# Two-layer attention trunk with dense FFN and top-two mixture of experts

A Trainium2 kernel in raw Bass, and a series of changes to it. Each change is traced through the code, then its result is given.

The kernel runs two attention layers, a dense FFN after the first and a routed mixture of experts after the second, on 256 tokens held as two tiles of 128. Weights arrive by DMA in units of up to 2048 columns in six `raw` slots; the scalar engine cuts each unit into `whi`, the vector engine forms `wlo`, and the tensor engine sums three products per tile in `ps`. The experts run as jobs of up to 128 gathered tokens: the first is unrolled, the middle ones sit in a `Fori` loop, and the last is unrolled again. Each job gathers tokens through `pick`, computes seven steps, and scatters the gated result back into `h` one job later. Counting semaphores such as `lo_ready`, `units_done`, `tlo_ready` and `ylo_ready` order the engines.

## The inputs

The reference program's inputs, by name, type and shape:

~~~text
x: float32 [1, 256, 1024]
mem: float32 [1, 256, 1024]
rel_bias_table: float32 [32, 12]
mem_norm: float32 [1024]
norm_mix: float32 [2, 1024]
norm_ffn: float32 [2, 1024]
final_norm: float32 [1024]
swa_w_in: float32 [1, 1024, 1408]
swa_sinks: float32 [1, 12]
swa_w_mem_kv: float32 [1, 1024, 512]
swa_w_out: float32 [1, 1024, 1024]
dil_w_in: float32 [1, 1024, 2560]
dil_w_mem_kv: float32 [1, 1024, 512]
dil_w_out: float32 [1, 512, 1024]
ffn_gate: float32 [1, 1024, 3584]
ffn_up: float32 [1, 1024, 3584]
ffn_down: float32 [1, 3584, 1024]
router: float32 [1, 1024, 8]
moe_gate: float32 [1, 8, 1024, 3584]
moe_up: float32 [1, 8, 1024, 3584]
moe_down: float32 [1, 8, 3584, 1024]
~~~

## The kernel

This version passes the check below. Parts that the changes do not touch are left out, as marked.

~~~python
from contextlib import ExitStack
import numpy as np
import concourse.bass as bass
from concourse import mybir
F32 = mybir.dt.float32
F32R = mybir.dt.float32r
I32 = mybir.dt.int32
ACT = mybir.ActivationFunctionType
ALU = mybir.AluOpType
AX = mybir.AxisListType
P = 128
D = 1024
SEQ = 256
TILES = SEQ // P
KT = D // P
DFF = 3584
FCH = 512
STEPS = DFF // FCH
FT = FCH // P
NE = 8
HD = 64
NH = 12
MH = 4
ITEMS = NH + MH
NEG = -1e30
LOWEST = -3e38
EPS = 1e-5
RAW = 6
CUT = 3
UNIT = 2048
SWA_IN = 1408
DIL_IN = 2560
MAX_OVER = (2 * SEQ) // (P + 1)
JOBS = NE + MAX_OVER
COLS = JOBS + 1
RLEN = 3 * P
CHUNKS = (
# ... lines 38 to 43 left out
FFN_UNITS = STEPS * 6
# ... lines 45 to 53 left out
C_SI, C_SO, C_DI, C_DO = 2, 5, 7, 12
ACT_EV = [sum(CHUNKS[i][0] not in ("so", "do") for i in range(c + 1)) for c in range(len(CHUNKS))]
DVE_EV = [sum(2 if CHUNKS[i][0] in ("so", "do") else 1 for i in range(c + 1)) for c in range(len(CHUNKS))]
TR_BANKS = [4, 4, 4, 4, 4, 2, 4]
TR0 = [sum(TR_BANKS[:i]) for i in range(len(TR_BANKS) + 1)]
T_MEM, T_MIX0, T_CAT0, T_FFN0, T_MIX1, T_CAT1, T_ROUTE = range(7)
XT_FREE = [0, FIRST[C_SI], FIRST[C_SO], FFN0, FIRST[C_DI], FIRST[C_DO]]
EV_MOE = TILES * STEPS
# ... lines 62 to 66 left out
def shape_constants():
# ... lines 68 to 85 left out
    return c, one
def wait(eng, sem, value):
    if not isinstance(value, int) or value > 0:
        eng.wait_ge(sem, value)
def free(ap, *dims):
    return bass.AP(ap.tensor, ap.offset, [list(ap.ap[0])] + [list(d) for d in dims])
def trunk(nc, x, mem, rel_bias_table, mem_norm, norm_mix, norm_ffn, final_norm, swa_w_in, swa_sinks,
# ... lines 93 to 103 left out
    bias_rows = [nc.dram_tensor(f"bias_rows_{i}", (NH, RLEN), F32, kind="Internal").ap() for i in range(2)]
    ctx = ExitStack()
    with ctx:
        def sb(name, shape, dt=F32, scope=ctx):
            return scope.enter_context(nc.sbuf_tensor(name, shape, dt))
        def sem(name):
            return ctx.enter_context(nc.semaphore(name))
# ... lines 111 to 158 left out
        ps = ctx.enter_context(nc.psum_tensor("ps", [P, 8, 512], F32))
        x_in, const_in, out_done = sem("x_in"), sem("const_in"), sem("out_done")
        mem_in = [sem("mem_in0"), sem("mem_in1")]
        onehot_in, table_in, sink_in, rw_in = sem("onehot_in"), sem("table_in"), sem("sink_in"), sem("rw_in")
        gain_in, x_gain_in = [sem("gain_in0"), sem("gain_in1")], sem("x_gain_in")
        raw_full = [sem(f"raw_full{i}") for i in range(RAW)]
        hi_ready, lo_ready, units_done = sem("hi_ready"), sem("lo_ready"), sem("units_done")
        table_one, rows_mm, rows_sb, rows_out, bias_in = (
            sem("table_one"), sem("rows_mm"), sem("rows_sb"), sem("rows_out"), sem("bias_in"))
        sq_done, std_done, rstd_done, hn_done = sem("sq_done"), sem("std_done"), sem("rstd_done"), sem("hn_done")
        tr_done, xhi_ready, xlo_ready = sem("tr_done"), sem("xhi_ready"), sem("xlo_ready")
        chunk_done, ev_act, ev_dve, y0_done = sem("chunk_done"), sem("ev_act"), sem("ev_dve"), sem("y0_done")
        qkT_done, qk_ready, s_done, nmr_done, nm_ready = (
            sem("qkT_done"), sem("qk_ready"), sem("s_done"), sem("nmr_done"), sem("nm_ready"))
        p_ready, pT_done, pT_ready, o_done, o_out = (
            sem("p_ready"), sem("pT_done"), sem("pT_ready"), sem("o_done"), sem("o_out"))
        fexp_in, fexp_out, cat_done = sem("fexp_in"), sem("fexp_out"), sem("cat_done")
        dve_chain = sem("dve_chain")
# ... lines 177 to 199 left out
        B_U, B_G, B_Y = (0, 1), (2, 3), ((4, 5), (6, 7))
        B_X, B_PUT, B_SC = (6, 7), 3, (1, 3, 6, 7)
        B_LG, B_RANK = (4, 6), 5
        def uses(c, rounds):
            return c // RAW + 1 + rounds
        def token_banks(op, t):
            n = TR_BANKS[op] // TILES
            return [(t * n + i, i) for i in range(n)]
        def part(x3, half, t):
            return x3[:, 4 * half:4 * half + 4, t * P:(t + 1) * P]
        def four(bank):
# ... lines 211 to 222 left out
        def _(sp):
            for t in range(TILES):
                sp.dma_start(hn[:, t, :], mem[0, t * P:(t + 1) * P, :]).then_inc(mem_in[t], 16)
            def load(c, rounds, src):
                wait(sp, lo_ready, c + RAW * rounds - RAW + 1)
                dst = raw[:, c % RAW, 0:span(c)].rearrange("p (k f) -> p k f", k=src.shape[-2])
                sp.dma_start(dst, src).then_inc(raw_full[c % RAW], 16)
            def load_chunks(lo, hi):
                for k in range(lo, hi):
# ... lines 232 to 249 left out
            load_chunks(C_DI, len(CHUNKS))
            def load_expert(job, e):
                for i in range(4):
                    load(MOE0 + i, STEPS * job, moe_in[i // 2][:, bass.ds(e, 1), i % 2 * 4:i % 2 * 4 + 4, 0:FCH])
# ... lines 254 to 305 left out
        def _(act):
            act.dma_start(mats[:, :], index_mats).then_inc(const_in, 16)
            nxt = [0]
            preloads = [0]
            def cut(c, rounds):
                act.wait_ge(raw_full[c % RAW], 16 * uses(c, rounds))
                wait(act, units_done, c + RAW * rounds - CUT + 1)
                act.activation(whi[:, c % CUT, 0:span(c)], raw[:, c % RAW, 0:span(c)], ACT.Copy).then_inc(hi_ready, 1)
            def cut_upto(n):
                while nxt[0] < n:
                    cut(nxt[0], 0)
                    nxt[0] += 1
# ... lines 318 to 321 left out
            def norm_root(k, t, src):
                scratch = h if k == 0 else hn
                act.activation(scratch[:, t, :], src[:, t, :], ACT.Square,
                               accum_out=ssq[:, 2 * k + t:2 * k + t + 1]).then_inc(sq_done, 1)
                act.wait_ge(sq_done, 2 * k + t + 1)
                act.activation(std[:, 2 * k + t:2 * k + t + 1], ssq[:, 2 * k + t:2 * k + t + 1], ACT.Sqrt, bias=eps,
                               scale=1.0 / D).then_inc(std_done, 1)
            def xT_hi(op, t):
                if (op, t) != (T_MIX0, 0):
                    wait(act, units_done, XT_FREE[op])
                for b, half in token_banks(op, t):
                    act.wait_ge(tr_done, TR0[op] + b + 1)
                    act.activation(part(xhi, half, t), four(b), ACT.Copy).then_inc(xhi_ready, 1)
            def chunk_out(c, dst):
                cut_upto(FIRST[c] + CHUNKS[c][2] // 4 + 2)
                act.wait_ge(chunk_done, c + 1)
                if c == C_SI + 1:
                    act.activation(*keys_twice(0), ACT.Copy)
                act.activation(dst, ps[:, 4 + 2 * (c % 2), 0:CHUNKS[c][1]], ACT.Copy).then_inc(ev_act, 1)
            def attention(layer):
                base = ITEMS * layer
                for n in range(ITEMS + 1):
                    if n < ITEMS and n % 2 == 0:
                        pair = (base + n) // 2
                        act.wait_ge(qkT_done, pair + 1)
                        wait(act, s_done, base + n - 2)
                        act.activation(qk[:, pair % 2, :], ps[:, 0, :], ACT.Copy).then_inc(qk_ready, 1)
                    if n >= 1:
                        i = n - 1
                        bank = 3 + (base + i) % 3
                        act.wait_ge(nm_ready, base + i + 1)
                        if i >= NH:
                            act.wait_ge(pT_done, base + i - 2)
                        w0 = P if i < NH else SEQ
                        for qb, (a, b) in enumerate([(0, w0), (w0, w0 + SEQ)]):
                            scores = probs[:, i % 3, a:b] if i < NH else ps[:, bank, a:b]
                            act.activation(probs[:, i % 3, a:b], scores, ACT.Exp,
                                           bias=sm[:, 32 + 16 * qb + i:33 + 16 * qb + i], scale=0.125,
                                           accum_out=sm[:, 64 + 16 * qb + i:65 + 16 * qb + i]).then_inc(p_ready, 1)
                    if n == ITEMS - 1:
                        act.wait_ge(fexp_in, layer + 1)
                        w = 2 * TILES * NH if layer == 0 else TILES * NH
                        act.activation(sm[:, 128:128 + w], sm[:, 128:128 + w], ACT.Exp).then_inc(fexp_out, 1)
# ... lines 365 to 367 left out
            def glu_thi(t, ev, unit):
                act.wait_ge(t_done, ev + 1)
                wait(act, units_done, unit)
                act.activation(thi[:, :, t * P:(t + 1) * P], ps[:, B_G[t], :].rearrange("p (k t) -> p k t", k=FT),
                               ACT.Copy).then_inc(thi_ready, 1)
            act.wait_ge(const_in, 16)
            preload(ACT.Sqrt)
            for t in range(TILES):
                act.wait_ge(mem_in[t], 16)
                norm_root(0, t, hn)
            act.dma_start(onehot[:, :, :], bias_onehot).then_inc(onehot_in, 16)
            act.dma_start(table[0:32, :], rel_bias_table).then_inc(table_in, 16)
            for t in range(TILES):
                xT_hi(T_MEM, t)
                cut_upto(t + 1)
            act.wait_ge(x_in, 16)
            for t in range(TILES):
                norm_root(1, t, h)
            chunk_out(0, memkv[:, 0, 0, :])
            act.wait_ge(chunk_done, 2)
            xT_hi(T_MIX0, 0)
            chunk_out(1, memkv[:, 1, 0, :])
            xT_hi(T_MIX0, 1)
            chunk_out(C_SI, proj[:, 0, 0:CHUNKS[C_SI][1]])
            act.wait_ge(rows_mm, 1)
            for g in range(4):
                n = NH if g == 0 else 4
                act.activation(rows[0:n, g, :], ps[0:n, g, 0:RLEN], ACT.Copy, scale=8.0).then_inc(rows_sb, 1)
            preload(ACT.Exp)
            for c in range(C_SI + 1, C_SO):
# ... lines 398 to 441 left out
            for t in range(TILES):
                act.wait_ge(ev_dve, DVE_EV[-1] - 2 + 2 * t)
                norm_root(4, t, h)
                for b, half in token_banks(T_ROUTE, t):
                    act.wait_ge(tr_done, TR0[T_ROUTE] + b + 1)
                    act.activation(part(xtf, half, t), four(b), ACT.Copy).then_inc(xtf_ready, 1)
                act.wait_ge(hn_done, 9 + t)
                act.activation(nhi[:, t, :], hn[:, t, :], ACT.Copy).then_inc(nhi_ready, 1)
            preload(ACT.Exp)
            cut_upto(MOE0 + 2)
# ... lines 452 to 455 left out
            def gather_hi(q):
                for b in range(2):
                    act.wait_ge(gx_done, 2 * q + b + 1)
                    act.activation(xhi[:, 4 * b:4 * b + 4, 0:P], four(B_X[b]), ACT.Copy).then_inc(gxhi, 1)
            def gather_put(q):
                act.wait_ge(put_done, q + 1)
                act.activation(put_next[:, :], ps[:, B_PUT, 0:SEQ], ACT.Copy).then_inc(put_out, 1)
                act.activation(gate_next[:, :], ps[:, B_PUT, SEQ:SEQ + 1], ACT.Copy).then_inc(put_out, 1)
            def y_hi(prev):
                act.wait_ge(units_done, prev * FFN_UNITS + FFN_UNITS + MOE0)
                for b in range(2):
                    act.activation(yhi[:, b * 512:(b + 1) * 512], ps[:, B_Y[0][b], :], ACT.Copy, scale=gate[:, 0:1])\
                        .then_inc(yhi_ready, 1)
            def expert(prev=None, final=False):
                first = prev is None
                job = 0 if first else prev + 1
                r = job * STEPS
                if first:
                    for i in range(3, 6):
                        cut(MOE0 + i, 0)
                    gather_put(0)
                else:
                    for i in range(2):
                        cut(MOE0 + i, r)
                    y_hi(prev)
                    for i in range(2, 6):
                        cut(MOE0 + i, r)
                glu_silu(0, r + EV_MOE, units_done, r * 6 + MOE0 + 4)
                if not first:
                    act.wait_ge(sc_done, 4 * prev + 4)
                act.wait_ge(put_out, 2 * job + 2)
                act.activation(put[:, :], put_next[:, :], ACT.Copy).then_inc(put_now, 1)
                act.activation(gate[:, :], gate_next[:, :], ACT.Copy).then_inc(put_now, 1)
                glu_thi(0, r + EV_MOE, r * 6 + MOE0 + 4)
                with act.Fori(1, STEPS) as s:
                    rs = s + job * STEPS
                    for i in range(4):
                        cut(MOE0 + i, rs)
                    glu_silu(0, rs + EV_MOE, units_done, rs * 6 + MOE0 + 2)
                    for i in range(2):
                        cut(MOE0 + 4 + i, rs)
                    glu_thi(0, rs + EV_MOE, rs * 6 + MOE0 + 4)
                if not final:
                    gather_hi(job + 1)
                    gather_put(job + 1)
# ... lines 501 to 513 left out
        def _(dve):
            nxt = [0]
            chain = [0]
            def link(ins):
                chain[0] += 1
                ins.then_inc(dve_chain, 1)
                dve.wait_ge(dve_chain, chain[0])
            def cut(c, rounds):
                dve.wait_ge(hi_ready, c + RAW * rounds + 1)
                n = span(c)
                dve.tensor_tensor(wlo[:, c % CUT, 0:n], raw[:, c % RAW, 0:n], whi[:, c % CUT, 0:n].bitcast(F32),
                                  ALU.subtract).then_inc(lo_ready, 1)
            def cut_upto(n):
                while nxt[0] < n:
                    cut(nxt[0], 0)
                    nxt[0] += 1
            def norm(k, t, src):
# ... lines 531 to 537 left out
                dve.scalar_tensor_tensor(hn[:, t, :], src[:, t, :], rstd[:, 2 * k + t:2 * k + t + 1],
                                         gain[:, k % 2, :], ALU.mult, ALU.mult).then_inc(hn_done, 1)
            def xT_lo(op, t):
                for b, half in token_banks(op, t):
                    dve.wait_ge(xhi_ready, TR0[op] + b + 1)
                    dve.tensor_tensor(part(xlo, half, t), four(b), part(xhi, half, t).bitcast(F32), ALU.subtract)\
                        .then_inc(xlo_ready, 1)
# ... lines 545 to 561 left out
            def attention(layer, factors, weights):
                base = ITEMS * layer
                for n in range(1, ITEMS + 3):
                    i = n - 1
                    if i < ITEMS:
                        dve.wait_ge(s_done, base + i + 1)
                        bank = 3 + (base + i) % 3
                        w0 = P if i < NH else SEQ
                        if i < NH:
                            wait(dve, pT_done, base + i - 2)
                            if i == 0:
                                dve.wait_ge(bias_in, 48 * (layer + 1))
                        for qb, (a, b) in enumerate([(0, w0), (w0, w0 + SEQ)]):
                            most = sm[:, 16 * qb + i:16 * qb + i + 1]
                            if i < NH:
                                last = dve.tensor_tensor_reduce(probs[:, i % 3, a:b], ps[:, bank, a:b],
                                                                bias[:, i, SEQ - (b - a):SEQ], 1.0, LOWEST,
                                                                ALU.add, ALU.max, most)
                            else:
                                last = dve.tensor_reduce(most, ps[:, bank, a:b], AX.X, ALU.max)
                            last.then_inc(nmr_done, 1)
                        dve.wait_ge(nmr_done, 2 * (base + i + 1))
                        dve.tensor_scalar(free(sm[:, 32 + i:33 + i], (16, 2)), free(sm[:, i:i + 1], (16, 2)), -0.125,
                                          None, ALU.mult).then_inc(nm_ready, 1)
                    i = n - 3
                    if 0 <= i < ITEMS:
                        dve.wait_ge(pT_done, base + i + 1)
                        wait(dve, o_done, base + i - 1)
                        w = 384 if i < NH else 512
                        dve.tensor_copy(probsT[:, i % 2, 0:w], ps[:, 1 + (base + i) % 2, 0:w]).then_inc(pT_ready, 1)
                    if n in (7, 11, 15):
                        g = (n - 7) // 4
                        dve.wait_ge(o_done, 4 * (4 * layer + g + 1))
                        dve.tensor_copy(oraw[:, :, 4 * g:4 * g + 4, :].rearrange("p q i d -> p q (i d)"),
                                        ps[:, 6 + g % 2, :].rearrange("p (q c) -> p q c", q=2)).then_inc(o_out, 1)
                    if n == ITEMS - 1:
                        factors()
                    if n == ITEMS + 1:
                        weights()
                link(dve.reciprocal(wts[:, :, NH:], den[:, :, NH:]))
# ... lines 602 to 607 left out
            def factors0():
# ... lines 609 to 615 left out
                dve.tensor_tensor(f, nm2, nm[:, :, 0:NH], ALU.subtract)
                dve.tensor_tensor(es, nm2, sink2, ALU.subtract).then_inc(fexp_in, 1)
            def weights0():
                f = sm[:, 128:152].rearrange("p (q i) -> p q i", q=2)
# ... lines 620 to 634 left out
            def weights1():
# ... lines 636 to 646 left out
                link(last)
            def glu_mul(t, ev):
                dve.wait_ge(silu_ready, ev + 1)
                dve.tensor_tensor(act_h[:, t, :], ps[:, B_U[t], :], silu[:, t, :], ALU.mult).then_inc(act_ready, 1)
            def glu_tlo(t, ev):
                dve.wait_ge(thi_ready, ev + 1)
                dve.tensor_tensor(tlo[:, :, t * P:(t + 1) * P], ps[:, B_G[t], :].rearrange("p (k t) -> p k t", k=FT),
                                  thi[:, :, t * P:(t + 1) * P].bitcast(F32), ALU.subtract).then_inc(tlo_ready, 1)
            dve.memset(table[32:33, :], 1.0).then_inc(table_one, 1)
            for t in range(TILES):
                norm(0, t, hn)
            for t in range(TILES):
                xT_lo(T_MEM, t)
                cut_upto(t + 1)
            for t in range(TILES):
                norm(1, t, h)
            chunk_out(0, memkv[:, 0, 1, :])
            xT_lo(T_MIX0, 0)
            chunk_out(1, memkv[:, 1, 1, :])
            xT_lo(T_MIX0, 1)
            for c in range(C_SI, C_SO):
                chunk_out(c, proj[:, 1, CHUNKS[c][3]:CHUNKS[c][3] + CHUNKS[c][1]])
# ... lines 669 to 764 left out
            dve.tensor_scalar(sel, rank, 2.0, None, ALU.is_lt).then_inc(rank_in, 1)
            dve.tensor_tensor(ex, l3, free(top, (1, 2), (0, NE)), ALU.subtract).then_inc(top_in, 1)
            n_lo(1)
            dve.wait_ge(rank_in, 1)
# ... lines 769 to 777 left out
            def combine_gates():
                dve.wait_ge(top_exp, 1)
                link(dve.tensor_tensor(ex, ex, sel.rearrange("p (t e) -> p t e", t=2), ALU.mult))
                link(dve.tensor_reduce(tot, ex, AX.X, ALU.add))
                link(dve.reciprocal(tot, tot))
                link(dve.tensor_tensor(comb[:, :, 0:NE], ex, free(tot, (1, 2), (0, NE)), ALU.mult))
                dve.tensor_scalar(over, rt[:, 576:584], float(P), None, ALU.is_gt).then_inc(comb_ready, 1)
            def table_of_jobs():
                dve.wait_ge(comb_ready, 1)
                om = rt[:, 400:464].rearrange("p (e f) -> p e f", e=NE)
                link(dve.tensor_tensor(om, free(over, (0, NE), (1, NE)), tri3, ALU.mult))
                link(dve.tensor_reduce(rt[:, 392:400], om, AX.X, ALU.add))
                oh = rt[:, 464:464 + NE * MAX_OVER]
                for o in range(MAX_OVER):
                    last = dve.scalar_tensor_tensor(oh[:, NE * o:NE * o + NE], rt[:, 392:400], float(o), over,
                                                    ALU.is_equal, ALU.mult)
                link(last)
                oh3 = oh.rearrange("p (o e) -> p o e", e=NE)
                both = free(oh[:, 0:1], (0, 2), (NE, MAX_OVER), (1, NE))
                n = NE * MAX_OVER
                place, gates = (free(rt[:, c:c + 1], (n, 2), (NE, MAX_OVER), (1, NE)) for c in (600, 600 + 2 * n))
                number = rt[:, 600 + 4 * n:600 + 5 * n].rearrange("p (o e) -> p o e", e=NE)
                dve.tensor_tensor(place, both, free(rt[:, 368:369], (NE, 2), (0, MAX_OVER), (1, NE)), ALU.mult)
                dve.tensor_tensor(gates, both, free(comb[:, 0, 0:1], (COLS, 2), (0, MAX_OVER), (1, NE)), ALU.mult)
                link(dve.tensor_tensor(number, oh3, free(expert_no, (0, MAX_OVER), (1, NE)), ALU.mult))
                red = rt[:, 560:560 + 2 * MAX_OVER].rearrange("p (t o) -> p t o", t=2)
                dve.tensor_reduce(red, place, AX.X, ALU.add)
                dve.tensor_reduce(comb[:, :, NE:JOBS], gates, AX.X, ALU.add)
                dve.tensor_reduce(rt[:, 570:570 + MAX_OVER], number, AX.X, ALU.add)
                link(dve.tensor_reduce(rt[:, 569:570], over, AX.X, ALU.add))
                dve.tensor_scalar(pos[:, :, NE:JOBS], red, -1.0 - P, None, ALU.add)
                link(dve.tensor_scalar(rt[:, 568:569], rt[:, 569:570], NE - 2.0, None, ALU.add))
                dve.tensor_copy(jobs_i[0:1, 0:2 + MAX_OVER], rt[0:1, 568:570 + MAX_OVER]).then_inc(table_ready, 1)
            def build_pick(q):
                wait(dve, put_done, q)
                for t in range(TILES):
                    dve.tensor_scalar(pick[:, t, :], iota, pos[:, t, bass.ds(q, 1)], None, ALU.is_equal)\
                        .then_inc(pick_ready, 1)
            def gather_lo(q):
                for b in range(2):
                    dve.wait_ge(gxhi, 2 * q + b + 1)
                    dve.tensor_tensor(xlo[:, 4 * b:4 * b + 4, 0:P], four(B_X[b]),
                                      xhi[:, 4 * b:4 * b + 4, 0:P].bitcast(F32), ALU.subtract).then_inc(gxlo, 1)
            def y_lo(prev):
                for b in range(2):
                    dve.wait_ge(yhi_ready, 2 * prev + 1 + b)
                    dve.scalar_tensor_tensor(ylo[:, b * 512:(b + 1) * 512], ps[:, B_Y[0][b], :], gate[:, 0:1],
                                             yhi[:, b * 512:(b + 1) * 512].bitcast(F32), ALU.mult, ALU.subtract)\
                        .then_inc(ylo_ready, 1)
            def add_scattered(prev):
                for n in range(4):
                    dve.wait_ge(sc_done, 4 * prev + 1 + n)
                    t, b = n // 2, n % 2
                    dve.tensor_tensor(h[:, t, b * 512:(b + 1) * 512], h[:, t, b * 512:(b + 1) * 512],
                                      ps[:, B_SC[n], :], ALU.add).then_inc(h_added, 1)
            def step(rs, last=False):
                for i in range(4):
                    cut(MOE0 + i, rs)
                glu_mul(0, rs + EV_MOE)
                cut(MOE0 + 4, rs)
                if last:
                    glu_tlo(0, rs + EV_MOE)
                cut(MOE0 + 5, rs)
                if not last:
                    glu_tlo(0, rs + EV_MOE)
            def expert(prev=None, final=False):
                first = prev is None
                job = 0 if first else prev + 1
                r = job * STEPS
                if first:
                    for i in range(3, 6):
                        cut(MOE0 + i, 0)
                    glu_mul(0, EV_MOE)
                    build_pick(1)
                else:
                    for i in range(2):
                        cut(MOE0 + i, r)
                    y_lo(prev)
                    if not final:
                        build_pick(job + 1)
                    for i in range(2, 6):
                        cut(MOE0 + i, r)
                    glu_mul(0, r + EV_MOE)
                    add_scattered(prev)
                glu_tlo(0, r + EV_MOE)
                with dve.Fori(1, STEPS - 1 if final else STEPS) as s:
                    step(s + job * STEPS)
                if final:
                    step(job * STEPS + STEPS - 1, True)
                if first:
                    table_of_jobs()
                if not final:
                    gather_lo(job + 1)
            cut_upto(MOE0 + 2)
            gather_lo(0)
            cut_upto(MOE0 + 3)
            combine_gates()
            expert()
            dve.wait_ge(table_ready, 1)
            middle = dve.value_load(jobs_i[0:1, 0:1], min_val=NE - 2, max_val=JOBS - 2)
            with dve.Fori(0, middle) as prev:
                expert(prev)
            expert(middle, True)
            y_lo(middle + 1)
            add_scattered(middle + 1)
# ... lines 883 to 885 left out
        def _(pe):
            def three(dst, ahi, alo, bhi, blo, start, stop):
                pe.matmul(dst, ahi, bhi, start=start, stop=False)
                pe.matmul(dst, ahi, blo, start=False, stop=False)
                return pe.matmul(dst, alo, bhi, start=False, stop=stop)
            def keep_warm(bank, n):
                for _ in range(n):
                    pe.matmul(ps[:, bank, 0:SEQ], ident, mats[:, 0:SEQ], start=True, stop=True)
# ... lines 894 to 904 left out
            def norm_transposed(k, op, t):
                pe.wait_ge(hn_done, 2 * k + t + 1)
                transpose_x(op, t)
            def chunk(c, op=None, between=None):
                _, width, rows_, _ = CHUNKS[c]
                if c >= 2:
                    pe.wait_ge(ev_act, ACT_EV[c - 2])
                    pe.wait_ge(ev_dve, DVE_EV[c - 2])
                n_units = rows_ // 4
                if op is None:
                    order = [(i, t) for i in range(n_units) for t in range(TILES)]
                else:
                    order = [(i, t) for t in range(TILES) for i in range(n_units)]
                for step, (i, t) in enumerate(order):
                    u = FIRST[c] + i
                    pe.wait_ge(lo_ready, u + 1)
                    if op is not None:
                        pe.wait_ge(xlo_ready, TR0[op] + t * n_units + i + 1)
                    dst = ps[:, 4 + 2 * (c % 2) + t, 0:width]
                    for j in range(4):
                        kt = 4 * i + j
                        cols = slice(j * width, (j + 1) * width)
                        last = three(dst, xhi[:, kt, t * P:(t + 1) * P], xlo[:, kt, t * P:(t + 1) * P],
                                     whi[:, u % CUT, cols], wlo[:, u % CUT, cols], kt == 0, kt == 4 * n_units - 1)
                    if t == TILES - 1:
                        last.then_inc(units_done, 1)
                    elif i == n_units - 1:
                        last.then_inc(chunk_done, 1)
                    if step == 0 and between is not None:
                        between()
            def attention(layer):
                base = ITEMS * layer
                for n in range(ITEMS + 4):
# ... lines 938 to 944 left out
                            if layer == 0 and n < NH:
                                keys = proj[:, t, K2 + n // 4 * 2 * HD:K2 + (n // 4 + 1) * 2 * HD]
                            else:
                                keys = proj[:, t, k:k + 2 * HD] if n < NH else memkv[:, layer, t, k:k + 2 * HD]
                            last = pe.transpose(ps[:, 0, SEQ + t * P:SEQ + (t + 1) * P], keys, ident)
                        last.then_inc(qkT_done, 1)
                    if n == 0:
                        keep_warm(1, 2)
                    i = n - 1
                    if 0 <= i < ITEMS:
                        pair = (base + i) // 2
                        half = slice(i % 2 * HD, (i % 2 + 1) * HD)
                        pe.wait_ge(qk_ready, pair + 1)
                        wait(pe, p_ready, 2 * (base + i - 2))
                        bank = 3 + (base + i) % 3
                        w0 = P if i < NH else SEQ
                        for qb in range(TILES):
                            nk = w0 if qb == 0 else SEQ
                            dst = ps[:, bank, qb * w0:qb * w0 + nk]
                            last = pe.matmul(dst, qk[half, pair % 2, qb * P:(qb + 1) * P],
                                             qk[half, pair % 2, SEQ:SEQ + nk], start=True, stop=True)
                        last.then_inc(s_done, 1)
                        if i < 2:
                            keep_warm(1, 1 + i)
                    i = n - 3
                    if 0 <= i < ITEMS:
                        pe.wait_ge(p_ready, 2 * (base + i + 1))
                        wait(pe, pT_ready, base + i - 1)
                        for j in range(3 if i < NH else 4):
                            last = pe.transpose(ps[:, 1 + (base + i) % 2, j * P:(j + 1) * P],
# ... lines 975 to 977 left out
                    if 0 <= i < ITEMS:
# ... lines 979 to 990 left out
                        last.then_inc(o_done, 1)
            def in_tile(c, rounds, t, bank, half):
                for j in range(4):
                    kt = 4 * half + j
# ... lines 995 to 997 left out
                return last
            def unit_in(c, rounds, tiles, bank, half, first_tile_done=None):
                pe.wait_ge(lo_ready, c + RAW * rounds + 1)
                for t in range(tiles):
                    last = in_tile(c, rounds, t, bank, half)
                    if first_tile_done is not None and t == 0:
                        last.then_inc(first_tile_done, 1)
                last.then_inc(units_done, 1)
            def out_tile(c, t, half, final):
                for j in range(2):
                    ft = 2 * half + j
# ... lines 1009 to 1013 left out
                return last
            def unit_out(c, rounds, tiles, half, final=False):
                pe.wait_ge(lo_ready, c + RAW * rounds + 1)
                for t in range(tiles):
                    last = out_tile(c, t, half, final)
                last.then_inc(units_done, 1)
            def hidden_t(t, ev):
                pe.wait_ge(act_ready, ev + 1)
                for j in range(FT):
                    last = pe.transpose(ps[:, B_G[t], j * P:(j + 1) * P], act_h[:, t, j * P:(j + 1) * P], ident)
                last.then_inc(t_done, 1)
            def products_in(c, rounds, tiles, ev=None):
                for i in range(2):
                    unit_in(c + i, rounds, tiles, B_U, i)
                if ev is not None:
                    pe.wait_ge(tlo_ready, ev)
                unit_in(c + 2, rounds, tiles, B_G, 0)
                unit_in(c + 3, rounds, tiles, B_G, 1, g_done if tiles > 1 else None)
            def clear_y(tiles):
                for t in range(tiles):
                    for b in range(2):
                        pe.matmul(ps[:, B_Y[t][b], :], zero[:, 0:P], zero[:, :], start=True, stop=False)
            pe.wait_ge(const_in, 16)
            for t in range(TILES):
                norm_transposed(0, T_MEM, t)
            keep_warm(7, 4)
            chunk(0, T_MEM)
            def x_transposed():
                for t in range(TILES):
                    norm_transposed(1, T_MIX0, t)
            chunk(1, T_MEM, x_transposed)
            chunk(C_SI, T_MIX0)
            pe.wait_ge(onehot_in, 16)
            pe.wait_ge(table_in, 16)
            pe.wait_ge(table_one, 1)
            for g in range(4):
                n = NH if g == 0 else 4
                heads = table[:, 0:NH] if g == 0 else table[:, 4 * g - 4:4 * g]
                last = pe.matmul(ps[0:n, g, 0:RLEN], heads, onehot[:, g, :], start=True, stop=True)
            last.then_inc(rows_mm, 1)
            for c in range(C_SI + 1, C_SO):
                chunk(c)
            pe.wait_ge(rows_sb, 4)
            keep_warm(1, 2)
            pe.wait_ge(ev_act, ACT_EV[C_SO - 1])
            pe.wait_ge(ev_dve, DVE_EV[C_SO - 1])
            attention(0)
            def mixed_transposed(layer, op, t):
                pe.wait_ge(cat_done, 2 * layer + t + 1)
                transpose_x(op, t)
# ... lines 1064 to 1067 left out
            for t in range(TILES):
                for i in range(2):
                    pe.wait_ge(lo_ready, FFN0 + i + 1)
                    pe.wait_ge(xlo_ready, TR0[T_FFN0] + 2 * t + i + 1)
                    last = in_tile(FFN0 + i, 0, t, B_U, i)
# ... lines 1073 to 1080 left out
            for t in range(TILES):
                hidden_t(t, t)
            with pe.Fori(1, STEPS) as s:
                products_in(FFN0 - 2, s, TILES, s * TILES)
                unit_out(FFN0 + 2, s, TILES, 0)
                for t in range(TILES):
                    hidden_t(t, s * TILES + t)
                unit_out(FFN0 + 3, s, TILES, 1)
            for t in range(TILES):
                pe.wait_ge(tlo_ready, EV_MOE - 1 + t)
                for i in range(2):
                    u = FFN0 + FFN_UNITS - 2 + i
                    pe.wait_ge(lo_ready, u + 1)
                    last = out_tile(u, t, i, True)
                    if t == 1:
                        last.then_inc(units_done, 1)
                    elif i == 1:
                        last.then_inc(y0_done, 1)
            norm_transposed(3, T_MIX1, 0)
            chunk(C_DI, T_MIX1, lambda: norm_transposed(3, T_MIX1, 1))
            for c in range(C_DI + 1, C_DO):
                chunk(c)
            keep_warm(1, 2)
            pe.wait_ge(ev_act, ACT_EV[C_DO - 1])
            pe.wait_ge(ev_dve, DVE_EV[C_DO - 1])
            attention(1)
            keep_warm(2, 2)
            mixed_transposed(1, T_CAT1, 0)
            keep_warm(2, 3)
            pe.wait_ge(ev_act, ACT_EV[C_DO - 1])
            pe.wait_ge(ev_dve, DVE_EV[C_DO - 1])
            for t in range(TILES):
                for c in (C_DO, C_DO + 1):
                    u = FIRST[c]
                    pe.wait_ge(lo_ready, u + 1)
                    pe.wait_ge(xlo_ready, TR0[T_CAT1] + t + 1)
                    for kt in range(4):
                        cols = slice(kt * 512, (kt + 1) * 512)
                        last = three(ps[:, 4 + 2 * (c % 2) + t, :], xhi[:, kt, t * P:(t + 1) * P],
                                     xlo[:, kt, t * P:(t + 1) * P], whi[:, u % CUT, cols], wlo[:, u % CUT, cols],
                                     kt == 0, kt == 3)
                    last.then_inc(chunk_done if t == 0 else units_done, 1)
                    if t == 0 and c == C_DO:
                        mixed_transposed(1, T_CAT1, 1)
            pe.wait_ge(rw_in, 16)
            for t in range(TILES):
                if t > 0:
                    keep_warm(B_LG[1], 5)
                norm_transposed(4, T_ROUTE, t)
                keep_warm(B_LG[1], 1)
                for kt in range(KT):
                    if kt % 4 == 0:
                        pe.wait_ge(xtf_ready, 2 * t + kt // 4 + 1)
                    last = pe.matmul(ps[:, B_LG[t], 0:NE], xtf[:, kt, t * P:(t + 1) * P], rw[:, kt, :],
                                     start=kt == 0, stop=kt == KT - 1)
            last.then_inc(logit_done, 1)
            keep_warm(7, 5)
            pe.wait_ge(rank_in, 1)
            sel = [rt[:, 336 + NE * t:336 + NE * (t + 1)] for t in range(TILES)]
            pe.matmul(ps[:, B_RANK, 0:NE], before, sel[0], start=True, stop=True)
            pe.matmul(ps[:, B_RANK, NE:2 * NE], ones, sel[0], start=True, stop=False)
            pe.matmul(ps[:, B_RANK, NE:2 * NE], before, sel[1], start=False, stop=True).then_inc(rank_done, 1)
            pe.matmul(ps[:, B_RANK + 2, 0:NE], ones, sel[0], start=True, stop=False)
            pe.matmul(ps[:, B_RANK + 2, 0:NE], ones, sel[1], start=False, stop=True).then_inc(rank_done, 1)
            def gather(q):
                pe.wait_ge(pick_ready, 2 * q + 2)
                for kt in range(KT):
# ... lines 1148 to 1156 left out
                for t in range(TILES):
                    last = pe.matmul(ps[:, B_PUT, SEQ:SEQ + 1], pick[:, t, :].bitcast(F32), comb[:, t, bass.ds(q, 1)],
                                     start=t == 0, stop=t == 1)
                last.then_inc(put_done, 1)
            def scatter(prev, final=False):
                pe.wait_ge(put_now, 2 * prev + 2)
                if not final:
                    pe.wait_ge(put_out, 2 * prev + 4)
                pe.wait_ge(yhi_ready, 2 * prev + 2)
                for n in range(4):
                    t, b = n // 2, n % 2
                    pe.matmul(ps[:, B_SC[n], :], put[:, t * P:(t + 1) * P], yhi[:, b * 512:(b + 1) * 512],
                              start=True, stop=False)
                pe.wait_ge(ylo_ready, 2 * prev + 2)
                for n in range(4):
                    t, b = n // 2, n % 2
                    pe.matmul(ps[:, B_SC[n], :], put[:, t * P:(t + 1) * P], ylo[:, b * 512:(b + 1) * 512],
                              start=False, stop=True).then_inc(sc_done, 1)
            def expert(prev=None, final=False):
                first = prev is None
                job = 0 if first else prev + 1
                r = job * STEPS
                if first:
                    keep_warm(1, 2)
                    gather(0)
                    keep_warm(1, 1)
                    for i in range(2):
                        pe.wait_ge(gxlo, i + 1)
                        unit_in(MOE0 + i, 0, 1, B_U, i)
                    for i in range(2):
                        unit_in(MOE0 + 2 + i, 0, 1, B_G, i)
                    gather_put(0)
                else:
                    pe.wait_ge(gxlo, 2 * job + 2)
                    products_in(MOE0, r, 1)
                    scatter(prev)
                clear_y(1)
                hidden_t(0, r + EV_MOE)
                with pe.Fori(1, STEPS) as s:
                    rs = s + job * STEPS
                    products_in(MOE0 - 2, rs, 1, rs + EV_MOE)
                    unit_out(MOE0 + 2, rs, 1, 0)
                    hidden_t(0, rs + EV_MOE)
                    unit_out(MOE0 + 3, rs, 1, 1)
                if not first:
                    pe.wait_ge(h_added, 4 * prev + 4)
                if not final:
                    gather(job + 1)
                    gather_put(job + 1)
                pe.wait_ge(tlo_ready, r + EV_MOE + STEPS)
                for i in range(2):
                    unit_out(MOE0 + FFN_UNITS - 2 + i, r, 1, i, True)
            pe.wait_ge(nlo_ready, 2)
            pe.wait_ge(zero_set, 2)
            expert()
            pe.wait_ge(table_ready, 1)
            middle = pe.value_load(jobs_i[0:1, 0:1], min_val=NE - 2, max_val=JOBS - 2)
            with pe.Fori(0, middle) as prev:
                expert(prev)
            expert(middle, True)
            scatter(middle + 1, True)
_INS = ["x", "mem", "rel_bias_table", "mem_norm", "norm_mix", "norm_ffn", "final_norm", "swa_w_in", "swa_sinks",
        "swa_w_mem_kv", "swa_w_out", "dil_w_in", "dil_w_mem_kv", "dil_w_out", "ffn_gate", "ffn_up", "ffn_down",
        "router", "moe_gate", "moe_up", "moe_down"]
def kernel(**inputs):
# ... lines 1222 to 1227 left out
    args = [nc.dram_tensor(f"in_{name}", a.shape, mybir.dt.from_np(a.dtype), kind="ExternalInput").ap()
            for name, a in arrays.items()]
    out = nc.dram_tensor("out_trunk", (1, SEQ, D), F32, kind="ExternalOutput").ap()
# ... lines 1231 to 1234 left out
~~~

## The check

Each version is built for the chip and then run in the instruction-level simulator with its race detector on. The run must end, and the outputs must be finite and agree with the reference within bounds. A version can fail by a data race (a PSUM bank conflict among them), a semaphore race, a deadlock, NaN or inf, wrong values, a read of memory that it has not written, or a refusal by the build. The simulator fills memory that was never written with NaN and refuses most reads of bytes that still belong to an earlier tile.

## Change 1, to the kernel above

~~~diff
--- before.py
+++ after.py
@@ -849,6 +849,7 @@
                         cut(MOE0 + i, 0)
                     glu_mul(0, EV_MOE)
                     build_pick(1)
+                    table_of_jobs()
                 else:
                     for i in range(2):
                         cut(MOE0 + i, r)
@@ -864,8 +865,6 @@
                     step(s + job * STEPS)
                 if final:
                     step(job * STEPS + STEPS - 1, True)
-                if first:
-                    table_of_jobs()
                 if not final:
                     gather_lo(job + 1)
             cut_upto(MOE0 + 2)
@@ -948,8 +947,6 @@
                                 keys = proj[:, t, k:k + 2 * HD] if n < NH else memkv[:, layer, t, k:k + 2 * HD]
                             last = pe.transpose(ps[:, 0, SEQ + t * P:SEQ + (t + 1) * P], keys, ident)
                         last.then_inc(qkT_done, 1)
-                    if n == 0:
-                        keep_warm(1, 2)
                     i = n - 1
                     if 0 <= i < ITEMS:
                         pair = (base + i) // 2
@@ -964,8 +961,6 @@
                             last = pe.matmul(dst, qk[half, pair % 2, qb * P:(qb + 1) * P],
                                              qk[half, pair % 2, SEQ:SEQ + nk], start=True, stop=True)
                         last.then_inc(s_done, 1)
-                        if i < 2:
-                            keep_warm(1, 1 + i)
                     i = n - 3
                     if 0 <= i < ITEMS:
                         pe.wait_ge(p_ready, 2 * (base + i + 1))
@@ -1054,7 +1049,6 @@
             for c in range(C_SI + 1, C_SO):
                 chunk(c)
             pe.wait_ge(rows_sb, 4)
-            keep_warm(1, 2)
             pe.wait_ge(ev_act, ACT_EV[C_SO - 1])
             pe.wait_ge(ev_dve, DVE_EV[C_SO - 1])
             attention(0)
@@ -1086,8 +1080,8 @@
                 for t in range(TILES):
                     hidden_t(t, s * TILES + t)
                 unit_out(FFN0 + 3, s, TILES, 1)
-            for t in range(TILES):
-                pe.wait_ge(tlo_ready, EV_MOE - 1 + t)
+            pe.wait_ge(tlo_ready, EV_MOE)
+            for t in range(TILES):
                 for i in range(2):
                     u = FFN0 + FFN_UNITS - 2 + i
                     pe.wait_ge(lo_ready, u + 1)
@@ -1100,13 +1094,10 @@
             chunk(C_DI, T_MIX1, lambda: norm_transposed(3, T_MIX1, 1))
             for c in range(C_DI + 1, C_DO):
                 chunk(c)
-            keep_warm(1, 2)
             pe.wait_ge(ev_act, ACT_EV[C_DO - 1])
             pe.wait_ge(ev_dve, DVE_EV[C_DO - 1])
             attention(1)
-            keep_warm(2, 2)
             mixed_transposed(1, T_CAT1, 0)
-            keep_warm(2, 3)
             pe.wait_ge(ev_act, ACT_EV[C_DO - 1])
             pe.wait_ge(ev_dve, DVE_EV[C_DO - 1])
             for t in range(TILES):
@@ -1134,7 +1125,6 @@
                     last = pe.matmul(ps[:, B_LG[t], 0:NE], xtf[:, kt, t * P:(t + 1) * P], rw[:, kt, :],
                                      start=kt == 0, stop=kt == KT - 1)
             last.then_inc(logit_done, 1)
-            keep_warm(7, 5)
             pe.wait_ge(rank_in, 1)
             sel = [rt[:, 336 + NE * t:336 + NE * (t + 1)] for t in range(TILES)]
             pe.matmul(ps[:, B_RANK, 0:NE], before, sel[0], start=True, stop=True)
@@ -1160,9 +1150,9 @@
                 last.then_inc(put_done, 1)
             def scatter(prev, final=False):
                 pe.wait_ge(put_now, 2 * prev + 2)
+                pe.wait_ge(ylo_ready, 2 * prev + 2)
                 if not final:
                     pe.wait_ge(put_out, 2 * prev + 4)
-                pe.wait_ge(yhi_ready, 2 * prev + 2)
                 for n in range(4):
                     t, b = n // 2, n % 2
                     pe.matmul(ps[:, B_SC[n], :], put[:, t * P:(t + 1) * P], yhi[:, b * 512:(b + 1) * 512],
~~~

The change moves `table_of_jobs` ahead of the first expert's loop on the vector engine, drops several `keep_warm` calls, merges the two `tlo_ready` waits after the dense FFN, and makes `scatter` wait for `ylo_ready` instead of `yhi_ready` ahead of its first matmuls. Two things are to be checked: whether `ylo_ready` in `scatter` also covers `yhi` without a circular wait, and whether `table_of_jobs` writes only `rt`, `pos` and `comb` columns not then in use.

`y_lo(prev)` waits for `yhi_ready` at `2 * prev + 1 + b` for b = 0 and 1, and adds one to `ylo_ready` per half. The count `2 * prev + 2` therefore implies that both halves of `yhi` are written. `y_lo(prev)` stands ahead of `add_scattered(prev)`, so it needs no `sc_done` of this scatter. `y_hi(prev)` itself waits only for the previous job's `units_done`, whose last `unit_out` the tensor engine issues before `scatter(prev)`. No circle forms, and the second `ylo_ready` wait is already met.

`table_of_jobs` waits for `comb_ready`, which `combine_gates` raises before `expert()`. It writes `rt` columns 392 to 487, 560 to 565, 568 to 572 and 600 to 719, columns 8 to 10 of `pos` and `comb`, and `jobs_i`. The first expert uses column 1 of `pos` in `build_pick(1)` and columns 0 and 1 of `comb` in `gather_put`. The vector and tensor engines read columns from 8 on only behind `table_ready`.

The dropped `keep_warm` matmuls carry no increment. The merged wait for 14 has `hidden_t(1, 13)` ahead of it on the tensor engine.

Verdict: it passes the check.

Result: the version passed the check.

## Change 2, to the kernel above

~~~diff
--- before.py
+++ after.py
@@ -163,6 +163,7 @@
         gain_in, x_gain_in = [sem("gain_in0"), sem("gain_in1")], sem("x_gain_in")
         raw_full = [sem(f"raw_full{i}") for i in range(RAW)]
         hi_ready, lo_ready, units_done = sem("hi_ready"), sem("lo_ready"), sem("units_done")
+        hi_begun, lo_begun = sem("hi_begun"), sem("lo_begun")
         table_one, rows_mm, rows_sb, rows_out, bias_in = (
             sem("table_one"), sem("rows_mm"), sem("rows_sb"), sem("rows_out"), sem("bias_in"))
         sq_done, std_done, rstd_done, hn_done = sem("sq_done"), sem("std_done"), sem("rstd_done"), sem("hn_done")
@@ -377,9 +378,13 @@
                 norm_root(0, t, hn)
             act.dma_start(onehot[:, :, :], bias_onehot).then_inc(onehot_in, 16)
             act.dma_start(table[0:32, :], rel_bias_table).then_inc(table_in, 16)
-            for t in range(TILES):
-                xT_hi(T_MEM, t)
-                cut_upto(t + 1)
+            xT_hi(T_MEM, 0)
+            act.wait_ge(raw_full[0], 16)
+            act.activation(whi[:, 0, 0:UNIT // 2], raw[:, 0, 0:UNIT // 2], ACT.Copy).then_inc(hi_begun, 1)
+            act.activation(whi[:, 0, UNIT // 2:], raw[:, 0, UNIT // 2:], ACT.Copy).then_inc(hi_ready, 1)
+            nxt[0] = 1
+            xT_hi(T_MEM, 1)
+            cut_upto(2)
             act.wait_ge(x_in, 16)
             for t in range(TILES):
                 norm_root(1, t, h)
@@ -655,9 +660,15 @@
             dve.memset(table[32:33, :], 1.0).then_inc(table_one, 1)
             for t in range(TILES):
                 norm(0, t, hn)
-            for t in range(TILES):
-                xT_lo(T_MEM, t)
-                cut_upto(t + 1)
+            xT_lo(T_MEM, 0)
+            for begun, ready, half in ((hi_begun, lo_begun, slice(0, UNIT // 2)),
+                                       (hi_ready, lo_ready, slice(UNIT // 2, UNIT))):
+                dve.wait_ge(begun, 1)
+                dve.tensor_tensor(wlo[:, 0, half], raw[:, 0, half], whi[:, 0, half].bitcast(F32), ALU.subtract)\
+                    .then_inc(ready, 1)
+            nxt[0] = 1
+            xT_lo(T_MEM, 1)
+            cut_upto(2)
             for t in range(TILES):
                 norm(1, t, h)
             chunk_out(0, memkv[:, 0, 1, :])
@@ -849,6 +860,7 @@
                         cut(MOE0 + i, 0)
                     glu_mul(0, EV_MOE)
                     build_pick(1)
+                    table_of_jobs()
                 else:
                     for i in range(2):
                         cut(MOE0 + i, r)
@@ -864,8 +876,6 @@
                     step(s + job * STEPS)
                 if final:
                     step(job * STEPS + STEPS - 1, True)
-                if first:
-                    table_of_jobs()
                 if not final:
                     gather_lo(job + 1)
             cut_upto(MOE0 + 2)
@@ -917,11 +927,16 @@
                     order = [(i, t) for t in range(TILES) for i in range(n_units)]
                 for step, (i, t) in enumerate(order):
                     u = FIRST[c] + i
-                    pe.wait_ge(lo_ready, u + 1)
+                    if u > 0 or t > 0:
+                        pe.wait_ge(lo_ready, u + 1)
+                    else:
+                        pe.wait_ge(lo_begun, 1)
                     if op is not None:
                         pe.wait_ge(xlo_ready, TR0[op] + t * n_units + i + 1)
                     dst = ps[:, 4 + 2 * (c % 2) + t, 0:width]
                     for j in range(4):
+                        if (u, t, j) == (0, 0, 2):
+                            pe.wait_ge(lo_ready, 1)
                         kt = 4 * i + j
                         cols = slice(j * width, (j + 1) * width)
                         last = three(dst, xhi[:, kt, t * P:(t + 1) * P], xlo[:, kt, t * P:(t + 1) * P],
@@ -1036,7 +1051,6 @@
             pe.wait_ge(const_in, 16)
             for t in range(TILES):
                 norm_transposed(0, T_MEM, t)
-            keep_warm(7, 4)
             chunk(0, T_MEM)
             def x_transposed():
                 for t in range(TILES):
@@ -1054,7 +1068,6 @@
             for c in range(C_SI + 1, C_SO):
                 chunk(c)
             pe.wait_ge(rows_sb, 4)
-            keep_warm(1, 2)
             pe.wait_ge(ev_act, ACT_EV[C_SO - 1])
             pe.wait_ge(ev_dve, DVE_EV[C_SO - 1])
             attention(0)
@@ -1086,8 +1099,8 @@
                 for t in range(TILES):
                     hidden_t(t, s * TILES + t)
                 unit_out(FFN0 + 3, s, TILES, 1)
-            for t in range(TILES):
-                pe.wait_ge(tlo_ready, EV_MOE - 1 + t)
+            pe.wait_ge(tlo_ready, EV_MOE)
+            for t in range(TILES):
                 for i in range(2):
                     u = FFN0 + FFN_UNITS - 2 + i
                     pe.wait_ge(lo_ready, u + 1)
~~~

The change cuts weight unit 0 in two halves, the first signalled by `hi_begun` and `lo_begun`, moves `table_of_jobs` earlier, drops two `keep_warm` calls and merges the `tlo_ready` waits. Two things are to be checked: whether every matmul of `chunk(0, T_MEM)` reads only finished parts of `whi` and `wlo`, and whether `tlo_ready` can reach `EV_MOE` before `y0_done` is signalled.

Two scalar-engine copies cut unit 0: columns 0 to 1023 raise `hi_begun`, the rest raise `hi_ready`. The vector engine follows with `lo_begun` and `lo_ready`, so `hi_ready` and `lo_ready` still gain one per unit. `dst` lies in one 512-column bank, so the slices of j = 0 and 1 end by column 1024, and they are read after `lo_begun`. Before j = 2, and again for t = 1, the tensor engine waits for `lo_ready` at 1; for unit 1 it waits for 2. `nxt[0] = 1` makes `cut_upto(2)` start at unit 1.

`EV_MOE` is 14, and `hidden_t(1, 13)` stands in the loop ahead of the merged wait. `glu_thi(1, 13)` needs `t_done` at 14 and `glu_tlo(1, 13)` needs `thi_ready` at 14. The last FFN cut, unit `FFN0 + 41`, needs `units_done` at `FFN0 + 39`, and the loop leaves `FFN0 + 40`. None of these waits names `y0_done`.

`table_of_jobs` waits only for `comb_ready` and its own `dve_chain` links, and writes columns 8 to 10 of `pos` and `comb`; the first expert uses columns 0 and 1.

Verdict: it passes the check.

Result: the version passed the check.

## Change 3, to the kernel above

~~~diff
--- before.py
+++ after.py
@@ -845,6 +845,7 @@
                 job = 0 if first else prev + 1
                 r = job * STEPS
                 if first:
+                    table_of_jobs()
                     for i in range(3, 6):
                         cut(MOE0 + i, 0)
                     glu_mul(0, EV_MOE)
@@ -860,18 +861,19 @@
                     glu_mul(0, r + EV_MOE)
                     add_scattered(prev)
                 glu_tlo(0, r + EV_MOE)
-                with dve.Fori(1, STEPS - 1 if final else STEPS) as s:
-                    step(s + job * STEPS)
-                if final:
-                    step(job * STEPS + STEPS - 1, True)
-                if first:
-                    table_of_jobs()
+                with dve.Fori(1, STEPS) as s:
+                    rs = s + job * STEPS
+                    for i in range(4):
+                        cut(MOE0 + i, rs)
+                    glu_mul(0, rs + EV_MOE)
+                    for i in range(2):
+                        cut(MOE0 + 4 + i, rs)
+                    glu_tlo(0, rs + EV_MOE)
                 if not final:
                     gather_lo(job + 1)
-            cut_upto(MOE0 + 2)
-            gather_lo(0)
             cut_upto(MOE0 + 3)
             combine_gates()
+            gather_lo(0)
             expert()
             dve.wait_ge(table_ready, 1)
             middle = dve.value_load(jobs_i[0:1, 0:1], min_val=NE - 2, max_val=JOBS - 2)
~~~

The change moves `table_of_jobs` to the start of the first expert, gives every expert's last step the ordinary order, and places `gather_lo(0)` after `combine_gates`. Two things are to be checked: whether `cut_upto(MOE0 + 3)` and `combine_gates` can finish before `gxlo` is signalled, and whether in the final step `cut(MOE0 + 5, rs)` can finish before `glu_tlo` signals `tlo_ready`.

`cut_upto(MOE0 + 3)` waits for `hi_ready` at `MOE0 + 3`. The scalar engine's first `expert` cuts from `range(3, 6)`, so unit `MOE0 + 2` is cut before that call and needs `units_done` at `MOE0`, all of it from units ahead of the experts. `combine_gates` waits for `top_exp`, the answer to `top_in` from routing. In the printed lines only the tensor engine waits on `gxlo`, after `gather(0)`, and what it holds back starts at unit `MOE0`. Between `gather(0)` and its second `gxlo` wait it writes only banks 1 and 0, so `gather_lo(0)` still finds its data in banks 6 and 7.

In the final step the scalar engine's `cut(MOE0 + 5, rs)` needs `units_done` at `MOE0 + 6 * rs + 3`. `unit_out(MOE0 + 2, rs, 1, 0)` supplies that count, ahead of `hidden_t` and of the wait for `r + EV_MOE + STEPS`. The cut needs nothing from this step's `glu_tlo`, which then adds the seventh count.

`table_of_jobs` finds `comb_ready` raised and writes columns 8 to 10 of `pos` and `comb`; the first expert uses columns 0 and 1.

Verdict: it passes the check.

Result: the version passed the check.

## Change 4, on top of change 2

~~~diff
--- before.py
+++ after.py
@@ -1051,6 +1051,7 @@
             pe.wait_ge(const_in, 16)
             for t in range(TILES):
                 norm_transposed(0, T_MEM, t)
+            keep_warm(7, 2)
             chunk(0, T_MEM)
             def x_transposed():
                 for t in range(TILES):
@@ -1068,6 +1069,7 @@
             for c in range(C_SI + 1, C_SO):
                 chunk(c)
             pe.wait_ge(rows_sb, 4)
+            keep_warm(1, 2)
             pe.wait_ge(ev_act, ACT_EV[C_SO - 1])
             pe.wait_ge(ev_dve, DVE_EV[C_SO - 1])
             attention(0)
@@ -1099,8 +1101,8 @@
                 for t in range(TILES):
                     hidden_t(t, s * TILES + t)
                 unit_out(FFN0 + 3, s, TILES, 1)
-            pe.wait_ge(tlo_ready, EV_MOE)
-            for t in range(TILES):
+            for t in range(TILES):
+                pe.wait_ge(tlo_ready, EV_MOE - 1 + t)
                 for i in range(2):
                     u = FFN0 + FFN_UNITS - 2 + i
                     pe.wait_ge(lo_ready, u + 1)
@@ -1137,17 +1139,13 @@
                         mixed_transposed(1, T_CAT1, 1)
             pe.wait_ge(rw_in, 16)
             for t in range(TILES):
-                if t > 0:
-                    keep_warm(B_LG[1], 5)
                 norm_transposed(4, T_ROUTE, t)
-                keep_warm(B_LG[1], 1)
                 for kt in range(KT):
                     if kt % 4 == 0:
                         pe.wait_ge(xtf_ready, 2 * t + kt // 4 + 1)
                     last = pe.matmul(ps[:, B_LG[t], 0:NE], xtf[:, kt, t * P:(t + 1) * P], rw[:, kt, :],
                                      start=kt == 0, stop=kt == KT - 1)
             last.then_inc(logit_done, 1)
-            keep_warm(7, 5)
             pe.wait_ge(rank_in, 1)
             sel = [rt[:, 336 + NE * t:336 + NE * (t + 1)] for t in range(TILES)]
             pe.matmul(ps[:, B_RANK, 0:NE], before, sel[0], start=True, stop=True)
@@ -1173,9 +1171,9 @@
                 last.then_inc(put_done, 1)
             def scatter(prev, final=False):
                 pe.wait_ge(put_now, 2 * prev + 2)
+                pe.wait_ge(ylo_ready, 2 * prev + 2)
                 if not final:
                     pe.wait_ge(put_out, 2 * prev + 4)
-                pe.wait_ge(yhi_ready, 2 * prev + 2)
                 for n in range(4):
                     t, b = n // 2, n % 2
                     pe.matmul(ps[:, B_SC[n], :], put[:, t * P:(t + 1) * P], yhi[:, b * 512:(b + 1) * 512],
~~~

The change restores two `keep_warm` calls and the per-tile `tlo_ready` waits, removes the `keep_warm` calls around routing, and makes `scatter` wait for `ylo_ready` before `put_out`. Two things are to be checked: whether the wait on `ylo_ready` also guarantees that `yhi` is complete, and whether `tlo_ready` at `EV_MOE - 1 + t` covers every part of `tlo` that `out_tile` reads for tile `t`.

Each half of `y_lo(prev)` waits for `yhi_ready` at `2 * prev + 1 + b` and then adds one to `ylo_ready`. At `ylo_ready` = `2 * prev + 2` the second half has run, and it had waited for `yhi_ready` at `2 * prev + 2`, the count of a complete `yhi`. `y_lo(prev)` precedes `add_scattered(prev)` on the vector engine, so it waits on nothing that `scatter(prev)` produces.

The dense FFN numbers its events `s * TILES + t`, so the last step has ev 12 for tile 0 and ev 13 for tile 1. `glu_tlo(0, 12)` makes the thirteenth increment and writes all `FT` slices of `tlo[:, :, 0:128]`; `glu_tlo(1, 13)` makes the fourteenth and writes columns 128 to 255. The waits are 13 for t = 0 and 14 for t = 1, so both halves i of a tile are covered, and the later write touches no tile 0 column.

The dropped routing `keep_warm` matmuls carry no increment. The logits begin with `start=kt == 0` and each rank sum with `start=True`, so neither used what those calls wrote.

Verdict: it passes the check.

Result: the version passed the check.

## Change 5, on top of change 1

~~~diff
--- before.py
+++ after.py
@@ -1125,6 +1125,7 @@
                     last = pe.matmul(ps[:, B_LG[t], 0:NE], xtf[:, kt, t * P:(t + 1) * P], rw[:, kt, :],
                                      start=kt == 0, stop=kt == KT - 1)
             last.then_inc(logit_done, 1)
+            keep_warm(7, 5)
             pe.wait_ge(rank_in, 1)
             sel = [rt[:, 336 + NE * t:336 + NE * (t + 1)] for t in range(TILES)]
             pe.matmul(ps[:, B_RANK, 0:NE], before, sel[0], start=True, stop=True)
@@ -1150,9 +1151,9 @@
                 last.then_inc(put_done, 1)
             def scatter(prev, final=False):
                 pe.wait_ge(put_now, 2 * prev + 2)
-                pe.wait_ge(ylo_ready, 2 * prev + 2)
                 if not final:
                     pe.wait_ge(put_out, 2 * prev + 4)
+                pe.wait_ge(yhi_ready, 2 * prev + 2)
                 for n in range(4):
                     t, b = n // 2, n % 2
                     pe.matmul(ps[:, B_SC[n], :], put[:, t * P:(t + 1) * P], yhi[:, b * 512:(b + 1) * 512],
~~~

The change puts `keep_warm(7, 5)` back before the `rank_in` wait and lets the first `scatter` matmuls wait for `yhi_ready` instead of `ylo_ready`. Two things are to be checked: whether bank 7 of `ps` holds nothing still to be read when `keep_warm(7, 5)` writes it, and whether `ylo` is read only after the remaining `ylo_ready` wait.

Bank 7 last held tile 1 of chunk `C_DO + 1` = 13, since 4 + 2 * 1 + 1 = 7. The vector engine's add of it into `h` is counted when `ev_dve` reaches `DVE_EV[-1]`. For t = 1 the scalar engine waits for `DVE_EV[-1] - 2 + 2 * t`, which is that full count, before its norm and its `xtf` copies. The tensor engine waits for `xtf_ready` at 3 and 4 in the logit loop of t = 1, ahead of `keep_warm(7, 5)`. The read is therefore over when bank 7 is written, and the next sum there, in `B_RANK + 2`, opens with `start=True`.

In `scatter` the four `yhi` matmuls follow `yhi_ready` at `2 * prev + 2`, two counts per job. The line `pe.wait_ge(ylo_ready, 2 * prev + 2)` still stands between the loops, and `y_lo` adds one count for each of its two halves. Every `ylo` matmul is issued behind that wait. The next `y_lo` stands behind `add_scattered(prev)`, which waits for `sc_done` at `4 * prev + 4`, so it cannot overwrite `ylo` early.

Verdict: it passes the check.

Result: the version passed the check.

## Change 6, on top of change 2

~~~diff
--- before.py
+++ after.py
@@ -856,11 +856,11 @@
                 job = 0 if first else prev + 1
                 r = job * STEPS
                 if first:
+                    table_of_jobs()
                     for i in range(3, 6):
                         cut(MOE0 + i, 0)
                     glu_mul(0, EV_MOE)
                     build_pick(1)
-                    table_of_jobs()
                 else:
                     for i in range(2):
                         cut(MOE0 + i, r)
@@ -872,16 +872,19 @@
                     glu_mul(0, r + EV_MOE)
                     add_scattered(prev)
                 glu_tlo(0, r + EV_MOE)
-                with dve.Fori(1, STEPS - 1 if final else STEPS) as s:
-                    step(s + job * STEPS)
-                if final:
-                    step(job * STEPS + STEPS - 1, True)
+                with dve.Fori(1, STEPS) as s:
+                    rs = s + job * STEPS
+                    for i in range(4):
+                        cut(MOE0 + i, rs)
+                    glu_mul(0, rs + EV_MOE)
+                    for i in range(2):
+                        cut(MOE0 + 4 + i, rs)
+                    glu_tlo(0, rs + EV_MOE)
                 if not final:
                     gather_lo(job + 1)
-            cut_upto(MOE0 + 2)
-            gather_lo(0)
             cut_upto(MOE0 + 3)
             combine_gates()
+            gather_lo(0)
             expert()
             dve.wait_ge(table_ready, 1)
             middle = dve.value_load(jobs_i[0:1, 0:1], min_val=NE - 2, max_val=JOBS - 2)
@@ -1051,6 +1054,7 @@
             pe.wait_ge(const_in, 16)
             for t in range(TILES):
                 norm_transposed(0, T_MEM, t)
+            keep_warm(7, 2)
             chunk(0, T_MEM)
             def x_transposed():
                 for t in range(TILES):
@@ -1068,6 +1072,7 @@
             for c in range(C_SI + 1, C_SO):
                 chunk(c)
             pe.wait_ge(rows_sb, 4)
+            keep_warm(1, 2)
             pe.wait_ge(ev_act, ACT_EV[C_SO - 1])
             pe.wait_ge(ev_dve, DVE_EV[C_SO - 1])
             attention(0)
@@ -1099,8 +1104,8 @@
                 for t in range(TILES):
                     hidden_t(t, s * TILES + t)
                 unit_out(FFN0 + 3, s, TILES, 1)
-            pe.wait_ge(tlo_ready, EV_MOE)
-            for t in range(TILES):
+            for t in range(TILES):
+                pe.wait_ge(tlo_ready, EV_MOE - 1 + t)
                 for i in range(2):
                     u = FFN0 + FFN_UNITS - 2 + i
                     pe.wait_ge(lo_ready, u + 1)
~~~

The change moves `table_of_jobs` to the start of the first expert, uses one step order throughout, puts `gather_lo(0)` after `combine_gates`, and restores two `keep_warm` calls and per-tile `tlo_ready` waits. Two things are to be checked: whether `cut_upto(MOE0 + 3)` and `combine_gates` can finish without `gxlo`, and whether the final step's `cut(MOE0 + 5, rs)` can finish before `glu_tlo`.

In the printed lines only the tensor engine waits on `gxlo`, first at `pe.wait_ge(gxlo, i + 1)`, and `gather(0)` precedes that wait. The vector engine's cut of unit `MOE0 + 2` waits for `hi_ready` at `MOE0 + 3`; the scalar cut behind it needs `units_done` at `MOE0`, reached before any expert unit. `combine_gates` needs `top_exp`, which answers `top_in` from routing. `gather_lo(0)` then reads banks 6 and 7, which nothing overwrites while the tensor engine waits.

For the final step, `products_in` and `unit_out(MOE0 + 2, rs, 1, 0)` bring `units_done` to `MOE0 + 6 * rs + 3`. That is the value the scalar engine's `cut(MOE0 + 5, rs)` waits for, and both calls precede the closing `tlo_ready` wait. The vector cut follows, then `glu_tlo` adds the count `r + EV_MOE + STEPS`.

`table_of_jobs` waits only for `comb_ready` and its own `dve_chain` links, and writes columns 8 to 10 of `pos` and `comb`, while columns 0 and 1 are in use. In the dense FFN, `glu_tlo(0, 12)` supplies 13 for tile 0 and `glu_tlo(1, 13)` supplies 14 for tile 1.

Verdict: it passes the check.

Result: the version passed the check.
